# A change to a kernel

A Trainium2 kernel in raw Bass for eight cores. Each change is traced through the code before it is run; then its result is given, and at the end why.

## The inputs

From the reference program:

~~~python
D_MODEL = 1024
BATCH = 1
SEQ = 2048
DEPTH = 1
N_MIXERS = 2
ATTN_HEADS = 16
ATTN_KV_HEADS = 2
ATTN_HEAD_DIM = 64
WINDOW = 128
BLOCK = 128
ATTN_QKV_WIDTH = (ATTN_HEADS + 2 * ATTN_KV_HEADS) * ATTN_HEAD_DIM
MLSTM_HEADS = 8
MLSTM_QK_DIM = 64
MLSTM_V_DIM = 128
CHUNK = 64
MLSTM_IN_WIDTH = MLSTM_HEADS * (2 * MLSTM_QK_DIM + 2 * MLSTM_V_DIM) + 2 * MLSTM_HEADS
D_FF = 2816
CONV_WIDTH = 3
PLE_DIM = 256
LN_EPS = 1e-5
ALPHA = (2.0 * DEPTH) ** 0.25
BETA = (8.0 * DEPTH) ** -0.25
kernel_name = "hybrid_swa_sink_mlstm_convffn_deepnorm"
N_ATTN_LAYERS = _n_layers_of(0)
N_MLSTM_LAYERS = _n_layers_of(1)
_drawn_inputs = setup_inputs
def setup_inputs(seed: int = 0) -> dict:
    key = jax.random.key(seed)
    ks = jax.random.split(key, 24)
    nrm = lambda k, shape: jax.random.normal(k, shape, jnp.float32)
    NA, NM = N_ATTN_LAYERS, N_MLSTM_LAYERS
    f_bias = jnp.broadcast_to(jnp.linspace(3.0, 6.0, MLSTM_HEADS, dtype=jnp.float32), (NM, MLSTM_HEADS))
    mlstm_b_gates = jnp.concatenate(
        [0.1 * nrm(ks[8], (NM, MLSTM_HEADS)), f_bias + 0.1 * nrm(ks[9], (NM, MLSTM_HEADS))], axis=-1)
    return {
        "x": nrm(ks[0], (BATCH, SEQ, D_MODEL)),
        "p": nrm(ks[1], (DEPTH, BATCH, SEQ, PLE_DIM)),
        "attn_w_qkv": nrm(ks[2], (NA, D_MODEL, ATTN_QKV_WIDTH)) * D_MODEL ** -0.5,
        "attn_b_qkv": 0.02 * nrm(ks[3], (NA, ATTN_QKV_WIDTH)),
        "attn_sinks": 0.5 * nrm(ks[4], (NA, ATTN_HEADS)),
        "attn_w_o": nrm(ks[5], (NA, ATTN_HEADS * ATTN_HEAD_DIM, D_MODEL)) * (ATTN_HEADS * ATTN_HEAD_DIM) ** -0.5 * BETA,
        "mlstm_w_in": nrm(ks[6], (NM, D_MODEL, MLSTM_IN_WIDTH)) * D_MODEL ** -0.5,
        "mlstm_b_gates": mlstm_b_gates,
        "mlstm_w_out": nrm(ks[7], (NM, MLSTM_HEADS * MLSTM_V_DIM, D_MODEL)) * (MLSTM_HEADS * MLSTM_V_DIM) ** -0.5 * BETA,
        "ln1_g": 1.0 + 0.02 * nrm(ks[10], (DEPTH, D_MODEL)),
        "ln1_b": 0.02 * nrm(ks[11], (DEPTH, D_MODEL)),
        "ffn_w_up": nrm(ks[12], (DEPTH, D_MODEL, 2 * D_FF)) * D_MODEL ** -0.5,
        "ffn_conv_w": nrm(ks[13], (DEPTH, CONV_WIDTH, 2 * D_FF)) * CONV_WIDTH ** -0.5,
        "ffn_conv_b": 0.02 * nrm(ks[14], (DEPTH, 2 * D_FF)),
        "ffn_w_down": nrm(ks[15], (DEPTH, D_FF, D_MODEL)) * D_FF ** -0.5 * BETA,
        "ple_w": nrm(ks[16], (DEPTH, PLE_DIM, D_MODEL)) * PLE_DIM ** -0.5,
        "ple_gate_w": nrm(ks[17], (DEPTH, D_MODEL, D_MODEL)) * D_MODEL ** -0.5,
        "ple_gate_b": 0.02 * nrm(ks[18], (DEPTH, D_MODEL)),
        "ln2_g": 1.0 + 0.02 * nrm(ks[19], (DEPTH, D_MODEL)),
        "ln2_b": 0.02 * nrm(ks[20], (DEPTH, D_MODEL)),
    }
def setup_inputs(seed=0):
    import zlib
    import numpy as np
    out = dict(_drawn_inputs(seed))
    spreads = {}
    factors = {'attn_b_qkv': 5.879,
     'attn_sinks': 5.822,
     'ln1_g': 2.987,
     'ln1_b': 2.894,
     'ffn_conv_b': 6.984,
     'ple_gate_b': 64.0,
     'ln2_g': 8.07,
     'ln2_b': 8.379}
    for name, (base, spread) in spreads.items():
        noise = np.random.default_rng([zlib.crc32(name.encode()), seed]).standard_normal(out[name].shape)
        drawn = base * np.exp(spread * noise) if base else spread * noise
        out[name] = __import__('jax').numpy.asarray(drawn.astype(out[name].dtype))
    for name, factor in factors.items():
        out[name] = (out[name] * factor).astype(out[name].dtype)
    return out
~~~

## The kernel

This version passes the check below. Parts that the changes do not touch are left out, as marked.

~~~python
from contextlib import ExitStack
import numpy as np
import concourse.bass as bass
from concourse import mybir
F32 = mybir.dt.float32
F32R = mybir.dt.float32r
ALU = mybir.AluOpType
ACT = mybir.ActivationFunctionType
P = 128
CORES = 8
SEQ, D = 2048, 1024
HEADS, KV, HD = 16, 2, 64
PAIRS = HEADS // KV
FF, PLE = 2816, 256
WINDOW, CONV = 128, 3
KT = D // P
NF = FF // P
HALF = 512
TOK = SEQ // CORES
TB = TOK // P
HALO = CONV - 1
NQ = HALO + TOK
NK = WINDOW + NQ
HK = HALO + P
HR = HALO * PAIRS
ALPHA = 2.0 ** 0.25
EPS = 1e-5
# ... lines 28 to 36 stand in the diff
EARLY = KT // 2 + 1
# ... lines 38 to 44 stand in the diff
RESIDUAL = [(half, b, part) for half in range(2) for b in range(2) for part in range(3)]
C_CONV = 0
# ... lines 47 to 50 left out
C_BV = C_BK + 1
C_END = C_BV + 1
# ... lines 53 to 73 stand in the diff
               "uu": lambda i: w_up[2 * i + 1], "d": lambda i: w_down[i]}
    with ExitStack() as ctx:
# ... lines 76 to 85 left out
        def new(name, shape, dt=F32):
            return nc.alloc_sbuf_tensor_at(name, shape, dt, offset=room(size(shape)))
        def share(*tensors):
            place = room(max(sum(size(s) for _, s, _ in ts) for ts in tensors))
            made = []
            for ts in tensors:
                o = place
                for name, shape, dt in ts:
                    made.append(nc.alloc_sbuf_tensor_at(name, shape, dt, offset=o))
                    o += size(shape)
            return made
        raw = [new(f"raw{i}", [P, 1024]) for i in range(RAW)]
        split = [[new(f"w{i}{part}", [P, 1024], F32R) for part in ("h", "l")] for i in range(SPLIT)]
        x_raw = new("x_raw", [P, KT, NK])
        xh, xl, x1h, x1l = share([("xh", [P, KT, NK], F32R), ("xl", [P, KT, NK], F32R)],
                                 [("x1h", [P, KT, NQ], F32R), ("x1l", [P, KT, NQ], F32R)])
        qh, ql, g2_b, b2_b, gelu0, gelu1, acth0, acth1, acth2, acth3, actl0, actl1, actl2, actl3, tap0, tap1 = share(
            [("qh", [P, PAIRS, NQ], F32R), ("ql", [P, PAIRS, NQ], F32R)],
# ... lines 104 to 110 stand in the diff
        xs, x1s, qs, os_ = (xh, xl), (x1h, x1l), (qh, ql), (oh, ol)
        acts = ((acth0, actl0), (acth1, actl1), (acth2, actl2), (acth3, actl3))
# ... lines 113 to 120 left out
        g1_b, b1_b, gate_bb = new("g1_b", [P, D]), new("b1_b", [P, D]), new("gate_bb", [P, D])
        cols, table = new("cols", [P, C_END]), new("table", [P, T_END])
        hal = new("hal", [P, H_END])
        ident, ones = new("ident", [P, P]), new("ones", [P, P])
# ... lines 125 to 127 left out
        rden, rden_b = new("rden", [P, 2, TB, KV]), new("rden_b", [P, 2, TB, KV, HD])
        rdenT = new("rdenT", [P, TOK])
# ... lines 130 to 135 stand in the diff
        hz, hsq = new("hz", [P, KT, HALO]), new("hsq", [P, KT, HALO])
        mhalf = new("mhalf", [P, HALO])
        stats, mv = new("stats", [P, TB, KT, 6]), new("mv", [P, TB, 2])
        rstd, shift = new("rstd", [P, TB, 1]), new("shift", [P, TB, 1])
        bank = [ctx.enter_context(nc.psum_tensor(f"bank{i}", [P, HALF], F32)) for i in range(8)]
        def sem(name):
            return ctx.enter_context(nc.semaphore(name))
# ... lines 143 to 149 left out
        rows1_in, rows2_in = sem("rows1_in"), sem("rows2_in")
        w_hi, w_lo_gp, w_lo_ve, w_used = sem("w_hi"), sem("w_lo_gp"), sem("w_lo_ve"), sem("w_used")
# ... lines 152 to 155 left out
        q_sum, q_hi, q_lo = sem("q_sum"), sem("q_hi"), sem("q_lo")
        qk_ps, logits_ok, exps_ok, rden_ok = sem("qk_ps"), sem("logits_ok"), sem("exps_ok"), sem("rden_ok")
        esink_ok, prob_turned, probT_ok = sem("esink_ok"), sem("prob_turned"), [sem("probT_ok0"), sem("probT_ok1")]
        rden_spread, h_read = sem("rden_spread"), sem("h_read")
        pv_ps, rden_turned, rdenT_ok, o_ok, o_hi, o_lo = (sem("pv_ps"), sem("rden_turned"), sem("rdenT_ok"), sem("o_ok"),
                                                          sem("o_hi"), sem("o_lo"))
        hq_zero, hq_ok = sem("hq_zero"), sem("hq_ok")
# ... lines 163 to 170 stand in the diff
        hz_ps, hz_mean, hz_sq, hz_sum, hz_hi, hz_lo = (sem("hz_ps"), sem("hz_mean"), sem("hz_sq"), sem("hz_sum"), sem("hz_hi"),
                                                        sem("hz_lo"))
        gate_ps, gate_sum, gate_sig, resid, rows1_ok = (sem("gate_ps"), sem("gate_sum"), sem("gate_sig"), sem("resid"),
                                                        sem("rows1_ok"))
        resid_in = sem("resid_in")
        tapg_ok, tapu_ok, convg_ok, gelu_ok = sem("tapg_ok"), sem("tapu_ok"), sem("convg_ok"), sem("gelu_ok")
# ... lines 177 to 191 stand in the diff
            return bank[f % 2 * 2 + (kind == "uu")]
        def added_by(f):
            return sum(part > 0 for _, _, part in RESIDUAL[:max(0, f - SUMS_FROM + 1)])
# ... lines 195 to 200 stand in the diff
            return (w_lo_ve, lows_before(u + 1, True)) if low_on_vector(u) else (w_lo_gp, lows_before(u + 1, False))
        def blocks(w):
            return w[:, :].rearrange("p (k m) -> p k m", k=KT)
        def f32(ap):
            return ap.bitcast(F32)
        block = ctx.enter_context(nc.Block())
        @block.sync
        def _(sp):
            def load(u):
# ... lines 210 to 215 stand in the diff
            def load_early(u, first, end):
                kind, n = ORDER[u]
                s = slice(early_part(u, first).start, early_part(u, end - 1).stop)
                sp.dma_start(raw[u][:, s], weights[kind](n)[:, s]).then_inc(early_in[u][first], 16)
            def load_x(first, end):
                sp.dma_start(x_raw[:, first:end, :], xT[:, first:end, :]).then_inc(x_in[first], 16)
# ... lines 222 to 237 left out
            sp.dma_start(table[:, 0:T_QS], tables[:, 0:T_QS]).then_inc(table_in, 16)
            load(EARLY + 1)
            sp.dma_start(p_raw[:, :, :], pT_in[:, :, :]).then_inc(p_in, 16)
            load(EARLY + 2)
            sp.dma_start(cols[:, 0:C_G1], columns[:, 0:C_G1]).then_inc(conv_in, 16)
            for u in range(EARLY + 3, UNIT["o", 0]):
# ... lines 244 to 249 stand in the diff
            for row, to in ((ln2_g, g2_b), (ln2_b, b2_b)):
                sp.dma_start(to[:, :], row[0, :].partition_broadcast(P)).then_inc(rows2_in, 16)
            for u in range(UNIT["ug", 1], len(ORDER)):
                load(u)
            for i, (b, first, end) in enumerate(OUT_PARTS):
                sp.wait_ge(y_ve, i + 1)
                sp.dma_start(out[b, :, first:end], y[:, b, first:end]).then_inc(stored, 16)
            sp.wait_ge(stored, 16 * len(OUT_PARTS))
        @block.tensor
        def _(pe):
            def mm3(o, a, b, start, stop):
# ... lines 261 to 272 stand in the diff
            def first_units():
                outs = (bank[B_K][:, 0:NK], q_bank(0)[:, 0:NQ], bank[B_V][:, 0:NK])
# ... lines 275 to 286 left out
            def tokens(x, first, n):
                return [lambda k, i=i: x[i][:, k, first:first + n] for i in range(2)]
# ... lines 289 to 313 left out
            def turn_v():
                pe.wait_ge(v_sum, 1)
                pe.wait_ge(ident_ok, 1)
                for i in range(TB + 1):
                    pe.transpose(bank[B_VT][:, i * P:(i + 1) * P], v_tmp[:, HALO + i * P:HALO + (i + 1) * P], ident[:, :])
                pe.transpose(bank[B_VT][0:HALO, HALF - P:HALF], v_tmp[:, 0:HALO], ident[:, :]).then_inc(v_turned, 1)
# ... lines 320 to 325 stand in the diff
                        for h in range(KV):
                            last = pe.transpose(bank[B_PT[b]][:, (2 * kt + h) * P:(2 * kt + h + 1) * P],
                                                prob[:, b, h, kt * P:(kt + 1) * P], ident[:, :])
                    last.then_inc(prob_turned, 1)
            def weigh_v(j):
# ... lines 331 to 338 stand in the diff
                    slots = slice(1, 3) if t == 1 else slice(t * 3 // 2, t * 3 // 2 + 1)
                    for h in range(KV):
# ... lines 341 to 343 left out
            def turn_rden(j):
                pe.wait_ge(rden_spread, j + 1)
                for b in range(TB):
                    last = pe.transpose(bank[B_PV[j % 2]][:, TOK + b * P:TOK + (b + 1) * P],
                                        rden_b[:, j % 2, b].rearrange("p h d -> p (h d)"), ident[:, :])
# ... lines 349 to 355 stand in the diff
                                         hqs[a][h * HD:(h + 1) * HD, :],
                                         ks[e][h * HD:(h + 1) * HD, 0:HK],
                                         start=n == 0, stop=n == 2, skip_group_check=True)
                last.then_inc(h_qk, 1)
            def halo_turn_prob():
                pe.wait_ge(h_exp, 1)
                for h in range(KV):
                    pe.transpose(bank[B_H][:, h * HR:(h + 1) * HR], hprob[0:HR, h, HALO:HK], ident[0:HR, 0:HR])
                for h in range(KV):
                    last = pe.transpose(bank[B_H][0:HALO, (KV + h) * HR:(KV + h + 1) * HR], hprob[0:HR, h, 0:HALO],
                                        ident[0:HR, 0:HR])
                last.then_inc(h_turned, 1)
            def halo_weigh_v():
                pe.wait_ge(h_probT, 1)
                for h in range(KV):
                    s = slice(h * HD, (h + 1) * HD)
                    pe.matmul(bank[B_H][0:HR, TOK + h * HD:TOK + (h + 1) * HD], hprobT[:, h, :], v[:, 0, s], start=True, stop=False,
                              skip_group_check=True)
                    last = pe.matmul(bank[B_H][0:HR, TOK + h * HD:TOK + (h + 1) * HD], hprobT_first[0:HALO, h, :], v_first[0:HALO, s],
                                     start=False, stop=True, skip_group_check=True)
                last.then_inc(h_pv, 1)
            def halo_turn_o():
                pe.wait_ge(h_o, 1)
                pe.transpose(bank[B_H][:, 0:HR], ho[0:HR, :], ident[0:HR, 0:HR]).then_inc(h_oT, 1)
            def embed(i, b, k):
                u = UNIT["p", i]
# ... lines 382 to 389 stand in the diff
                if k == 1:
# ... lines 391 to 413 stand in the diff
            def turn_x1(k):
                if k == 1:
                    pe.wait_ge(ple_ok, 2 * TB - 1)
# ... lines 417 to 495 left out
            for j in range(PAIRS - 1):
# ... lines 497 to 504 left out
                        embed(0, 0, k)
                if j >= 1:
# ... lines 507 to 531 stand in the diff
            turn_x1(0)
            turn_x1(1)
            for k in range(KT):
                gates(k)
# ... lines 536 to 542 stand in the diff
                    halo_mean(hsq[:, :, :])
            pe.wait_ge(hz_lo, 1)
# ... lines 545 to 551 left out
        def _(sc):
            def copy(o, i):
                return sc.activation(o, i, ACT.Copy)
            def high(kind, i):
                u = UNIT[kind, i]
                sc.wait_ge(raw_in[u % RAW], 16 * (u // RAW + (u % RAW >= EARLY)))
                if u >= SPLIT:
                    sc.wait_ge(w_used, u - SPLIT + 1)
                copy(split[u % SPLIT][0][:, :], raw[u % RAW][:, :]).then_inc(w_hi, 1)
# ... lines 561 to 583 left out
            def halo_exps():
                sc.wait_ge(h_max, 1)
                for h in range(KV):
                    sc.activation(hprob[0:HR, h, :], hprob[0:HR, h, :], ACT.Exp, scale=hal[0:HR, H_SLOPE + h:H_SLOPE + h + 1],
                                  bias=hbias[0:HR, h:h + 1], accum_out=hden[0:HR, h:h + 1])
                sc.activation(hesink[0:HR, :], hsmx[0:HR, :], ACT.Exp).then_inc(h_exp, 1)
            def prob_out(j):
                sc.wait_ge(prob_turned, j * TB + 1)
                if j >= 1:
                    sc.wait_ge(pv_ps, j)
# ... lines 594 to 600 stand in the diff
                else:
                    sc.wait_ge(*used("p", i))
                copy(ple[:, b, i * HALF:(i + 1) * HALF], bank[B_PLE[i][b]][:, :]).then_inc(ple_ok, 1)
# ... lines 604 to 624 left out
            for j in range(PAIRS):
# ... lines 626 to 630 left out
                    o_high(j - 2)
                exps(j)
# ... lines 633 to 647 stand in the diff
                if j == PAIRS - 2:
# ... lines 649 to 680 stand in the diff
                    sc.wait_ge(hz_sum, 1)
                    copy(x1h[:, :, 0:HALO], hz[:, :, :]).then_inc(hz_hi, 1)
# ... lines 683 to 720 left out
        def _(ve):
            def own():
                ve.drain()
            def low(kind, i):
                u = UNIT[kind, i]
                w = split[u % SPLIT]
                ve.wait_ge(w_hi, u + 1 - EARLY)
                ve.tensor_tensor(w[1][:, :], raw[u % RAW][:, :], f32(w[0][:, :]), ALU.subtract).then_inc(w_lo_ve, 1)
# ... lines 729 to 742 left out
            def logits(j):
                ve.wait_ge(qk_ps, j + 1)
                if j >= 1:
                    ve.wait_ge(prob_turned, TB * j)
                for b in range(TB):
                    for h in range(KV):
                        last = ve.tensor_tensor_reduce(prob[:, b, h, :], bank[B_QK[h]][:, b * 2 * P:(b + 1) * 2 * P],
                                                       table[:, T_DIST + b * 2 * P:T_DIST + (b + 1) * 2 * P],
                                                       -SLOPES[h * PAIRS + j], nsink_b[:, h, j:j + 1],
                                                       ALU.add, ALU.min, negm[:, j % 2, b, h:h + 1])
                    last.then_inc(logits_ok, 1)
# ... lines 754 to 759 left out
            def prob_out(j):
                ve.wait_ge(prob_turned, j * TB + 2)
                if j >= 1:
                    ve.wait_ge(pv_ps, j)
                ve.tensor_copy(probT[:, 2:4].rearrange("p a h q -> p (a h q)"), bank[B_PT[1]][:, :]).then_inc(probT_ok[1], 1)
            def divide_o(j):
                pv = bank[B_PV[j % 2]]
                ve.wait_ge(rdenT_ok, j + 1)
# ... lines 768 to 774 stand in the diff
                ve.tensor_tensor(xl[:, k, :], x_raw[:, k, :], f32(xh[:, k, :]), ALU.subtract).then_inc(x_lo, 1)
# ... lines 776 to 793 left out
            for j in range(PAIRS):
                if j >= 2:
# ... lines 796 to 801 stand in the diff
                        last = ve.tensor_tensor_reduce(hprob[0:HR, h, :], bank[B_HS[h]][0:HR, 0:HK],
# ... lines 803 to 809 stand in the diff
                    low_o(j - 2)
# ... lines 811 to 818 left out
                if j == PAIRS - 1:
                    own()
                    ve.scalar_tensor_tensor(hbias[0:HR, :], hm[0:HR, :], -1.0, hal[0:HR, H_SLOPE:H_SLOPE + KV],
# ... lines 822 to 893 stand in the diff
                                 cols[:, C_B1 + k:C_B1 + k + 1], ALU.mult, ALU.add).then_inc(x1_sum, 1)
# ... lines 895 to 908 left out
            add_x1(0)
# ... lines 910 to 917 stand in the diff
                    add_x1(k + 2)
# ... lines 919 to 922 left out
            ve.tensor_tensor(x1l[:, :, 0:HALO], hz[:, :, :], f32(x1h[:, :, 0:HALO]), ALU.subtract).then_inc(hz_lo, 1)
# ... lines 924 to 951 left out
                old_taps("ug", 0, f, tapg_ok).then_inc(convg_ok, 1)
                old_taps("uu", 1, f, tapu_ok)
# ... lines 954 to 988 left out
        def _(gp):
            gp.memset(ones[:, :], 1.0 / D).then_inc(ones_ok, 1)
            gp.memset(ident[:, :], 0.0).then_inc(const_ok, 1)
            gp.memset(mhalf[:, :], -0.5)
            for i in range(2):
                last = gp.memset(f32(hqs[i][:, :]), 0.0)
            last.then_inc(hq_zero, 1)
            gp.wait_ge(const_ok, 1)
            gp.affine_select(out=ident[:, :], in_=ident[:, :], compare_op=ALU.not_equal, fill=1.0, base=0,
                             pattern=[[-1, P]], channel_multiplier=1).then_inc(ident_ok, 1)
            def lows(first, end):
                for u in range(first, end):
                    if not low_on_vector(u):
                        w = split[u % SPLIT]
                        gp.wait_ge(w_hi, u + 1 - EARLY)
                        gp.tensor_tensor(w[1][:, :], raw[u % RAW][:, :], f32(w[0][:, :]), ALU.subtract).then_inc(w_lo_gp, 1)
# ... lines 1005 to 1009 left out
            def spread_rden(j):
                gp.wait_ge(rden_ok, j + 1)
                gp.tensor_copy(rden_b[:, j % 2], rden[:, j % 2].unsqueeze(3).to_broadcast([P, TB, KV, HD])).then_inc(rden_spread, 1)
            for j in range(PAIRS - 1):
                spread_rden(j)
                if j < PAIRS - 2:
                    lows(UNIT["q", 3] + j, UNIT["q", 4] + j)
# ... lines 1017 to 1028 stand in the diff
                return ap.unsqueeze(1).to_broadcast([P, KT, HALO])
            lows(UNIT["g", 3], UNIT["g", 5])
            gp.wait_ge(hz_mean, 1)
            gp.tensor_tensor(hz[:, :, :], x_raw[:, :, NK - NQ:NK - TOK], per_token(hmean[:, :]), ALU.subtract)
            gp.drain()
            gp.tensor_tensor(hsq[:, :, :], hz[:, :, :], hz[:, :, :], ALU.mult).then_inc(hz_sq, 1)
# ... lines 1035 to 1041 left out
            gp.drain()
            gp.tensor_tensor(hz[:, :, :], hz[:, :, :], per_block(cols[:, C_B1:C_B1 + KT]), ALU.add)
            gp.drain()
            gp.tensor_scalar(hz[:, :, :], hz[:, :, :], table[:, T_REAL:T_REAL + 1], None, ALU.mult).then_inc(hz_sum, 1)
# ... lines 1046 to 1052 stand in the diff
                gp.tensor_tensor(y[:, b, :], y[:, b, :], b1_b[:, :], ALU.add).then_inc(resid, 1)
                lows(UNIT["d", 2 * b + 1], UNIT["d", 2 * b + 2])
            lows(UNIT["d", 2 * TB], len(ORDER))
            for b in range(TB):
                gp.wait_ge(ln2_var, b + 1)
                inverse_deviation(rstd[:, b, :], mv[:, b, 1:2]).then_inc(ln2_rstd, 1)
def halo_and_tokens(a, core, before):
    first = core * TOK - before
# ... lines 1061 to 1064 left out
def shape_tables(core):
# ... lines 1066 to 1068 left out
    table = np.zeros((P, T_END), np.float32)
# ... lines 1070 to 1074 left out
    for j in range(PAIRS):
        for h in range(KV):
# ... lines 1077 to 1082 stand in the diff
        for j in range(PAIRS):
            for h in range(KV):
# ... lines 1085 to 1087 left out
def kernel(**inputs):
# ... lines 1089 to 1095 left out
    first = np.stack([wkv[0], wq[0], wkv[1]]).reshape(len(FIRST), P, KT // 2, 2, P).transpose(2, 1, 3, 0, 4)
# ... lines 1097 to 1099 left out
    columns = np.concatenate([
        conv.transpose(3, 2, 1, 0).reshape(P, -1), a["ln1_g"][0].reshape(KT, P).T, a["ln1_b"][0].reshape(KT, P).T,
# ... lines 1102 to 1108 stand in the diff
        "w_down": a["ffn_w_down"][0].reshape(NF, P, D),
        "columns": columns,
# ... lines 1111 to 1113 left out
    shared = {name: np.ascontiguousarray(value) for name, value in shared.items()}
    maps = []
    for core in range(CORES):
        table, halo = shape_tables(core)
# ... lines 1118 to 1126 stand in the diff
    build(nc, *args, result)
    done = run_bass_kernel_spmd(nc, maps, core_ids=list(range(CORES)))
    return np.concatenate([r["result"].reshape(TOK, D) for r in done.results], axis=0).reshape(1, SEQ, D)
~~~

## The check

Each version is built for the chip and then run in the instruction-level simulator with its race detector on. The run must end, and the outputs must be finite and agree with the reference within bounds. A version can fail by a data race, a semaphore race, a deadlock, NaN or inf, wrong values, a read of memory that it has not written, or a refusal by the build. The simulator fills memory that was never written with NaN and refuses most reads of bytes that still belong to an earlier tile. The race detector takes semaphore waits and drains, with what follows from them, as order. Queue order serves between TensorE's matmuls and transposes, except in the row-tile case below; on another engine it does not order a compute instruction's write after an earlier compute instruction's read, whatever the distance. It also counts as data races, when nothing orders them, two engines on one PSUM bank and 32-partition quadrant, reads included; two matmuls from different row tiles of one tiling mode into one bank and quadrant; and two Pool instructions in which different Q7 cores both read or both write the same 16 partitions, the cores being counted from each operand's start partition. A wait on an engine's compute instruction covers its earlier compute instructions. Most reads of SBUF or PSUM bytes last written under another tensor's name are refused, padding included.

## Change 1, to the kernel above

~~~diff
--- before.py
+++ after.py
@@ -28,9 +28,10 @@
 MASKED = -1e30
 SLOPES = [2.0 ** (-8.0 * (h + 1) / HEADS) for h in range(HEADS)]
 LATE = 4
+O_FIRST = 4
 FIRST = ("k", "q0", "v")
 ORDER = ([("e", t) for t in range(KT // 2)] + [("q", j) for j in range(1, PAIRS)] + [("p", 0)]
-         + [("o", n) for n in range(KT)] + [("p", 1)] + [("g", k) for k in range(KT)] + [("ug", 0), ("uu", 0)]
+         + [("o", j) for j in range(PAIRS)] + [("p", 1)] + [("g", k) for k in range(KT)] + [("ug", 0), ("uu", 0)]
          + [u for f in range(1, NF - LATE + 1) for u in (("ug", f), ("uu", f), ("d", f - 1))]
          + [u for f in range(NF - LATE + 1, NF) for u in (("ug", f), ("uu", f))] + [("d", f) for f in range(NF - LATE, NF)])
 UNIT = {name: u for u, name in enumerate(ORDER)}
@@ -38,7 +39,7 @@
 X_PARTS = [(0, 1), (1, 2), (2, 4), (4, 6), (6, 7), (7, 8)]
 RAW = 6
 SPLIT = 6
-WARM_START, WARM_LN1 = 16, 5
+WARM_START, WARM_LN1 = 16, 2
 ACTS = LATE
 SUMS_FROM = 6
 OUT_PARTS = [(0, 0, HALF), (0, HALF, D), (1, 0, HALF), (1, HALF, HALF + HALF // 2), (1, HALF + HALF // 2, D)]
@@ -53,21 +54,21 @@
 T_DIST = 0
 T_QS = T_DIST + TB * 2 * P
 T_REAL = T_QS + PAIRS
-T_END = T_REAL + 1
+T_SEL = T_REAL + 1
+T_END = T_SEL + HALO
 H_DIST = 0
 H_SLOPE = H_DIST + HK
 H_INV = H_SLOPE + KV
 H_SINK = H_INV + KV
 H_END = H_SINK + KV
-Z_PARTS = [(0, 4), (4, 6), (6, 7), (7, 8)]
-ZN_PARTS = [(0, 1), (1, 4), (4, 7), (7, 8)]
+ZN_PARTS = [(0, 1), (1, 4), (4, 8)]
 ZN_FIRST = [n for n, _ in ZN_PARTS]
 def low_on_vector(u):
     kind, i = ORDER[u]
-    return (kind == "d" and 1 <= i < NF - LATE) or (kind in ("o", "g") and i % 2 == 1) or (kind, i) == ("ug", 0)
+    return (kind == "d" and 1 <= i < NF - LATE) or (kind in ("o", "g") and i % 2 == 1 and (kind, i) != ("g", 1)) or (kind, i) == ("ug", 0)
 def lows_before(u, vector):
     return sum(low_on_vector(i) == vector for i in range(EARLY, u))
-def build(nc, xT, pT_in, w_first, w_q, w_o, w_ple, w_gate, w_up, w_down, columns, tables, halo_tables, sinks,
+def build(nc, xT, pT_in, w_first, w_q, w_o, w_ple, w_gate, w_up, w_down, x_rows, columns, tables, halo_tables, sinks,
           ln1_g, ln1_b, gate_b, ln2_g, ln2_b, out):
     weights = {"e": lambda i: w_first[i], "q": lambda i: w_q[i - 1], "p": lambda i: w_ple[i],
                "o": lambda i: w_o[i], "g": lambda i: w_gate[i], "ug": lambda i: w_up[2 * i],
@@ -104,7 +105,7 @@
             [("g2_b", [P, D], F32), ("b2_b", [P, D], F32)] + [(f"gelu{i}", [P, TOK], F32) for i in range(2)]
             + [(f"act{part}{i}", [P, TOK], F32R) for part in "hl" for i in range(ACTS)]
             + [(f"tap{i}", [P, TOK], F32) for i in range(2)])
-        oh, ol, zn, gate = share([("oh", [P, PAIRS, NQ], F32R), ("ol", [P, PAIRS, NQ], F32R)],
+        oh, ol, zn, gate = share([("oh", [P, PAIRS, TOK], F32R), ("ol", [P, PAIRS, TOK], F32R)],
                                  [("zn", [P, TB, D], F32), ("gate", [P, TB, D], F32)])
         prob, probT, y = share([("prob", [P, TB, KV, 2 * P], F32), ("probT", [P, 2 * TB, KV, P], F32)],
                                [("y", [P, TB, D], F32)])
@@ -130,6 +131,9 @@
         hprob, hprobT, hprobT_first = new("hprob", [P, KV, HK]), new("hprobT", [P, KV, HR]), new("hprobT_first", [P, KV, HR])
         hqs = [new(f"hq{part}", [P, P], F32R) for part in ("h", "l")]
         ho = new("ho", [P, KV * HD])
+        hoT = new("hoT", [P, PAIRS, HALO])
+        hsum = new("hsum", [P, HALF])
+        x_tok = new("x_tok", [P, TB, D])
         hsink, hm, hbias, hsmx, hesink, hden, hrden = (
             new(n, [P, KV]) for n in ("hsink", "hm", "hbias", "hsmx", "hesink", "hden", "hrden"))
         hmean, hvar = new("hmean", [P, HALO]), new("hvar", [P, HALO])
@@ -163,8 +167,9 @@
         h_qk, h_max, h_exp, h_turned, h_probT = sem("h_qk"), sem("h_max"), sem("h_exp"), sem("h_turned"), sem("h_probT")
         h_pv, h_o, h_oT, h_hi, h_lo = sem("h_pv"), sem("h_o"), sem("h_oT"), sem("h_hi"), sem("h_lo")
         ple_ps, ple_ok = sem("ple_ps"), sem("ple_ok")
-        z_ok, z_turned, z_read, ln1_ok, zn_ve, zn_act = sem("z_ok"), sem("z_turned"), sem("z_read"), sem("ln1_ok"), sem("zn_ve"), \
-            sem("zn_act")
+        o_ps, ln1_ok, zn_ve, zn_act, x_tok_in = sem("o_ps"), sem("ln1_ok"), sem("zn_ve"), sem("zn_act"), sem("x_tok_in")
+        halo_used = sem("halo_used")
+        hsum_ok, hz_turned, hz_ok = sem("hsum_ok"), sem("hz_turned"), sem("hz_ok")
         x1_turned, x1_sum, x1_hi, x1_lo = sem("x1_turned"), sem("x1_sum"), sem("x1_hi"), sem("x1_lo")
         ln1_var, ln1_rstd, ln2_var, ln2_rstd, hz_var, hz_rstd = (sem("ln1_var"), sem("ln1_rstd"), sem("ln2_var"),
                                                                  sem("ln2_rstd"), sem("hz_var"), sem("hz_rstd"))
@@ -177,15 +182,15 @@
         prod_ok, act_hi, act_lo, down_ps = sem("prod_ok"), sem("act_hi"), sem("act_lo"), sem("down_ps")
         y_ve, stored = sem("y_ve"), sem("stored")
         B_Q, B_QK, B_PT, B_PV, B_V, B_VT = (0, 1), (2, 3), (4, 5), (6, 7), 6, 7
-        B_K, B_H, B_HS = B_PT[0], 0, (0, 6)
-        B_O, B_X1, B_PLE, B_HALO = (0, 1), (1, 2), ((1, 1), (2, 3)), 3
+        B_K, B_H, B_HS = B_PT[0], 0, (0, B_PT[1])
+        B_WARM, B_X1, B_PLE, B_HALO = 1, (1, 2), ((1, 1), (2, 0)), 3
         def rows_bank(b, half):
             return 4 + 2 * half + b
         def z_rows(b, n, end=None):
             end = end or n + 1
-            if n == KT - 1:
-                return bank[B_O[0]][:, b * P:(b + 1) * P]
             return bank[rows_bank(b, n // 4)][:, n % 4 * P:(n % 4 + end - n) * P]
+        def halo_sums():
+            return bank[B_HALO][:, HALF // 2:HALF // 2 + KT * HALO].rearrange("p (k t) -> p k t", k=KT)
         def q_bank(j):
             return bank[B_Q[(j + 1) % 2]]
         def up_bank(kind, f):
@@ -195,6 +200,8 @@
         def early_part(u, i):
             width = len(FIRST) * P if ORDER[u][0] == "e" else HALF
             return slice(i * width, (i + 1) * width)
+        def raw_of(u):
+            return raw[u % RAW]
         def used(kind, i):
             return w_used, UNIT[kind, i] + 1
         def low_done(u):
@@ -210,6 +217,8 @@
                 kind, i = ORDER[u]
                 if RAW <= u < RAW + EARLY:
                     sp.wait_ge(early_lo, 2 * (u - RAW + 1))
+                elif u >= RAW and ORDER[u - RAW][0] == "o":
+                    sp.wait_ge(halo_used, 1 + ORDER[u - RAW][1] // O_FIRST)
                 elif u >= RAW:
                     sp.wait_ge(*low_done(u - RAW))
                 sp.dma_start(raw[u % RAW][:, :], weights[kind](i)).then_inc(raw_in[u % RAW], 16)
@@ -244,6 +253,8 @@
                 load(u)
             for row, to in ((ln1_g, g1_b), (ln1_b, b1_b), (gate_b, gate_bb)):
                 sp.dma_start(to[:, :], row[0, :].partition_broadcast(P)).then_inc(rows1_in, 16)
+            for b in range(TB):
+                sp.dma_start(x_tok[:, b, :], x_rows[b]).then_inc(x_tok_in, 16)
             for u in range(UNIT["o", 0], UNIT["ug", 1]):
                 load(u)
             sp.wait_ge(*used("o", 0))
@@ -261,12 +272,10 @@
                 pe.matmul(o, a[0], b[0], start=start, stop=False, skip_group_check=True)
                 pe.matmul(o, a[0], b[1], start=False, stop=False, skip_group_check=True)
                 return pe.matmul(o, a[1], b[0], start=False, stop=stop, skip_group_check=True)
-            def stationary(u, o, x, x_ready=None):
+            def stationary(u, o, x):
                 pe.wait_ge(*low_done(u))
                 w = split[u % SPLIT]
                 for k in range(KT):
-                    if x_ready == o_lo and k == PAIRS - 1:
-                        pe.wait_ge(o_lo, PAIRS)
                     last = mm3(o, [blocks(w[i])[:, k, :] for i in range(2)], [x[i](k) for i in range(2)],
                                k == 0, k == KT - 1)
                 last.then_inc(w_used, 1)
@@ -320,6 +329,8 @@
             def turn_prob(j):
                 for b in range(TB):
                     pe.wait_ge(exps_ok, j * TB + b + 1)
+                    if (j, b) == (PAIRS - 1, 1):
+                        pe.wait_ge(h_read, 1)
                     if j >= 1:
                         pe.wait_ge(probT_ok[b], j)
                     for kt in range(2):
@@ -331,8 +342,6 @@
                 pe.wait_ge(v_ok, 1)
                 if j >= 2:
                     pe.wait_ge(o_lo, j - 1)
-                if j == PAIRS - 2:
-                    pe.wait_ge(h_read, 1)
                 for b in range(TB):
                     pe.wait_ge(probT_ok[b], j + 1)
                 for t, first, end in ((1, 0, TOK), (0, 0, P), (2, P, TOK)):
@@ -349,7 +358,8 @@
                 last.then_inc(rden_turned, 1)
             def halo_scores():
                 pe.wait_ge(hq_ok, 1)
-                pe.wait_ge(o_lo, PAIRS - 3)
+                pe.wait_ge(q_lo, PAIRS)
+                pe.wait_ge(probT_ok[1], PAIRS - 1)
                 for n, (a, e) in enumerate(((0, 0), (0, 1), (1, 0))):
                     for h in range(KV):
                         last = pe.matmul(bank[B_HS[h]][:, 0:HK],
@@ -382,8 +392,8 @@
                 if (b, k) == (0, 0):
                     pe.wait_ge(*low_done(u))
                     pe.wait_ge(p_lo, 1)
-                if k == 0 and (i, b) != (0, 0):
-                    pe.wait_ge(ple_ok, 1 if i == 0 else 2)
+                if (i, b, k) == (0, 1, 0):
+                    pe.wait_ge(ple_ok, 1)
                 w = split[u % SPLIT]
                 last = mm3(bank[B_PLE[i][b]][:, :], [ps_[e][:, k, b * P:(b + 1) * P] for e in range(2)],
                            [w[e][:, k * HALF:(k + 1) * HALF] for e in range(2)], k == 0, k == 1)
@@ -391,23 +401,34 @@
                     last.then_inc(w_used if b == TB - 1 else ple_ps, 1)
             def keep_warm(n):
                 for _ in range(n):
-                    pe.matmul(bank[B_O[1]][:, 0:P], ones[:, :], ones[:, :], start=True, stop=True, skip_group_check=True)
-            def project_o(n):
-                if n == 0:
-                    pe.wait_ge(h_lo, 1)
-                    pe.wait_ge(o_lo, PAIRS - 1)
-                if n == 1:
-                    pe.wait_ge(ple_ok, TB)
-                if n >= 2:
-                    pe.wait_ge(z_ok, n - 1)
-                stationary(UNIT["o", n], bank[B_O[n % 2]][:, 0:NQ], tokens(os_, 0, NQ), o_lo)
-            def turn_z(n):
-                pe.wait_ge(z_ok, n + 1)
-                if n == Z_PARTS[1][1]:
-                    pe.wait_ge(z_read, 2)
-                for b in range(TB):
-                    last = pe.transpose(z_rows(b, n), x_raw[:, n, NK - TOK + b * P:NK - TOK + (b + 1) * P], ident[:, :])
-                last.then_inc(z_turned, 1)
+                    pe.matmul(bank[B_WARM][:, 0:P], ones[:, :], ones[:, :], start=True, stop=True, skip_group_check=True)
+            def project_o(j, b, half, last_use):
+                u = UNIT["o", j]
+                pe.wait_ge(*low_done(u))
+                pe.wait_ge(o_lo, PAIRS if half or j >= O_FIRST else j + 1)
+                w = split[u % SPLIT]
+                last = mm3(bank[rows_bank(b, half)][:, :], [os_[i][:, j, b * P:(b + 1) * P] for i in range(2)],
+                           [w[i][:, half * HALF:(half + 1) * HALF] for i in range(2)], j == 0, j == PAIRS - 1)
+                if last_use:
+                    last.then_inc(w_used, 1)
+                return last
+            def project_halo(first, end):
+                pe.wait_ge(h_lo, 1)
+                for j in range(first, end):
+                    w = raw_of(UNIT["o", j])
+                    for half in range(2):
+                        g = (j % 2 * 2 + half) * 32
+                        last = pe.matmul(bank[B_HALO][g:g + HALO, :], hoT[:, j, :], w[:, half * HALF:(half + 1) * HALF],
+                                         start=j < 2, stop=j >= PAIRS - 2, skip_group_check=True)
+                last.then_inc(halo_used, 1)
+            def turn_halo():
+                pe.wait_ge(hsum_ok, 1)
+                for k in range(KT):
+                    for i in range(2):
+                        g = (2 * i + k // 4) * 32
+                        last = pe.matmul(halo_sums()[:, k, :], hsum[g:g + HALO, k % 4 * P:(k % 4 + 1) * P],
+                                         table[g:g + HALO, T_SEL:T_SEL + HALO], start=i == 0, stop=i == 1, skip_group_check=True)
+                last.then_inc(hz_turned, 1)
             def wait_normalised(part):
                 pe.wait_ge(zn_ve, part + 1)
                 pe.wait_ge(zn_act, part + 1)
@@ -507,25 +528,39 @@
                     weigh_v(j - 1)
                     turn_rden(j - 1)
                 turn_prob(j)
+            scores(PAIRS - 1)
             halo_scores()
-            scores(PAIRS - 1)
             embed(0, 1, 0)
             weigh_v(PAIRS - 2)
             turn_rden(PAIRS - 2)
             turn_prob(PAIRS - 1)
-            halo_turn_prob()
             embed(0, 1, 1)
-            halo_weigh_v()
             weigh_v(PAIRS - 1)
-            halo_turn_o()
-            turn_rden(PAIRS - 1)
-            for n in range(KT):
-                project_o(n)
-                if n >= 1:
-                    turn_z(n - 1)
+            for j in range(O_FIRST):
+                for b in range(TB):
+                    project_o(j, b, 0, False)
+                if j == 0:
+                    halo_turn_prob()
+                    turn_rden(PAIRS - 1)
+                elif j == 1:
+                    halo_weigh_v()
+                elif j == 2:
+                    halo_turn_o()
+            project_halo(0, O_FIRST)
+            for j in range(O_FIRST):
+                for b in range(TB):
+                    project_o(j, b, 1, b == TB - 1)
+            for b in range(TB):
+                for half in range(2):
+                    if (b, half) == (TB - 1, 1):
+                        project_halo(O_FIRST, PAIRS)
+                    for j in range(O_FIRST, PAIRS):
+                        last = project_o(j, b, half, (b, half) == (TB - 1, 1))
+                    if (b, half) != (TB - 1, 1):
+                        last.then_inc(o_ps, 1)
             embed(1, 0, 0)
-            turn_z(KT - 1)
             embed(1, 0, 1)
+            turn_halo()
             for k in range(2):
                 embed(1, 1, k)
             keep_warm(WARM_LN1)
@@ -536,7 +571,7 @@
                 if k + 2 < KT:
                     turn_x1(k + 2)
                 if k == 0:
-                    pe.wait_ge(ple_ok, 2 * TB)
+                    pe.wait_ge(hz_ok, 1)
                     halo_mean(x_raw[:, :, NK - NQ:NK - TOK])
                 if k == 2:
                     pe.wait_ge(hz_sq, 1)
@@ -594,7 +629,7 @@
                 copy(probT[:, 0:2].rearrange("p a h q -> p (a h q)"), bank[B_PT[0]][:, :]).then_inc(probT_ok[0], 1)
             def o_high(j):
                 sc.wait_ge(o_ok, j + 1)
-                copy(oh[:, j, HALO:NQ], bank[B_PV[j % 2]][:, 0:TOK]).then_inc(o_hi, 1)
+                copy(oh[:, j, :], bank[B_PV[j % 2]][:, 0:TOK]).then_inc(o_hi, 1)
             def ple_out(i, b):
                 if b == 0:
                     sc.wait_ge(ple_ps, i + 1)
@@ -633,15 +668,17 @@
                 if j + 1 < PAIRS:
                     q_high(j + 1)
                 else:
+                    prob_out(PAIRS - 1)
                     halo_exps()
-                    prob_out(PAIRS - 1)
                 exp_sink(j)
                 if j + 3 < PAIRS:
                     high("q", j + 3)
                 elif j + 3 == PAIRS:
                     high("p", 0)
-                else:
-                    high("o", j + 2 - PAIRS)
+                elif j == PAIRS - 2:
+                    high("o", 0)
+                if j == PAIRS - 2:
+                    high("o", 1)
                 if j == 1:
                     sc.wait_ge(p_in, 16)
                     copy(ps_[0][:, :, :], p_raw[:, :, :]).then_inc(p_hi, 1)
@@ -649,32 +686,36 @@
                     ple_out(0, 0)
             rden_out(PAIRS - 2)
             o_high(PAIRS - 2)
-            sc.wait_ge(h_oT, 1)
-            copy(oh[:, :, 0:HALO], bank[B_H][:, 0:HR].rearrange("p (t j) -> p j t", t=HALO)).then_inc(h_hi, 1)
+            for n in range(2, 3):
+                high("o", n)
             rden_out(PAIRS - 1)
             o_high(PAIRS - 1)
             ple_out(0, 1)
-            for n in range(2, KT):
+            high("o", 3)
+            sc.wait_ge(h_oT, 1)
+            copy(hoT[:, :, :], bank[B_H][:, 0:HR].rearrange("p (t j) -> p j t", t=HALO)).then_inc(h_lo, 1)
+            for n in range(4, PAIRS):
                 high("o", n)
             high("p", 1)
-            for k in range(3):
-                high("g", k)
-            ple_out(1, 0)
+            high("g", 0)
+            sc.wait_ge(*used("o", PAIRS - 1))
             sc.wait_ge(ln1_ok, 1)
             def normalise_z(part):
                 n, end = ZN_PARTS[part]
-                if part == len(ZN_PARTS) - 1:
-                    sc.wait_ge(zn_ve, part + 1)
-                sc.activation(zn[:, 1, n * P:end * P], z_rows(1, n, end), ACT.Identity, scale=rstd[:, 1, :],
-                              bias=shift[:, 1, :]).then_inc(zn_act, 1)
-            normalise_z(0)
-            normalise_z(1)
+                sc.activation(zn[:, 0, n * P:end * P], z_rows(0, n, end), ACT.Identity, scale=rstd[:, 0, :],
+                              bias=shift[:, 0, :]).then_inc(zn_act, 1)
+            for part in range(2):
+                normalise_z(part)
+            sc.wait_ge(halo_used, 2)
+            copy(hsum[:, :], bank[B_HALO][:, :]).then_inc(hsum_ok, 1)
+            high("g", 1)
+            ple_out(1, 0)
+            normalise_z(2)
             ple_out(1, 1)
+            high("g", 2)
             for k in range(KT):
                 sc.wait_ge(x1_sum, k + 1)
                 copy(x1h[:, k, HALO:NQ], bank[B_X1[k % 2]][:, 0:TOK]).then_inc(x1_hi, 1)
-                if k in (0, 1):
-                    normalise_z(k + 2)
                 if k + 3 < KT:
                     high("g", k + 3)
                 if k == KT - 2:
@@ -768,7 +809,7 @@
                 ve.tensor_tensor(pv[:, 0:TOK], pv[:, 0:TOK], rdenT[:, :], ALU.mult).then_inc(o_ok, 1)
             def low_o(j):
                 ve.wait_ge(o_hi, j + 1)
-                ve.tensor_tensor(ol[:, j, HALO:NQ], bank[B_PV[j % 2]][:, 0:TOK], f32(oh[:, j, HALO:NQ]),
+                ve.tensor_tensor(ol[:, j, :], bank[B_PV[j % 2]][:, 0:TOK], f32(oh[:, j, :]),
                                  ALU.subtract).then_inc(o_lo, 1)
             for k in range(KT):
                 ve.wait_ge(x_hi, k + 1)
@@ -796,6 +837,7 @@
                     divide_o(j - 2)
                 if j >= 1:
                     prob_out(j - 1)
+                logits(j)
                 if j == PAIRS - 1:
                     ve.wait_ge(h_qk, 1)
                     for h in range(KV):
@@ -803,7 +845,6 @@
                                                        hal[0:HR, H_DIST:H_DIST + HK], 1.0, hsink[0:HR, h:h + 1],
                                                        ALU.add, ALU.max, hm[0:HR, h:h + 1])
                     last.then_inc(h_read, 1)
-                logits(j)
                 if j + 1 < PAIRS:
                     add_q(j + 1)
                 if j >= 2:
@@ -822,72 +863,66 @@
                                             ALU.mult, ALU.mult)
                     own()
                     ve.tensor_tensor(hsmx[0:HR, :], hal[0:HR, H_SINK:H_SINK + KV], hbias[0:HR, :], ALU.add).then_inc(h_max, 1)
-                    ve.wait_ge(h_turned, 1)
-                    ve.tensor_copy(hprobT[:, :, :].rearrange("p h r -> p (h r)"), bank[B_H][:, 0:KV * HR])
-                    ve.tensor_copy(hprobT_first[0:HALO, :, :].rearrange("p h r -> p (h r)"),
-                                   bank[B_H][0:HALO, KV * HR:2 * KV * HR]).then_inc(h_probT, 1)
+                    low("o", 1)
                     prob_out(PAIRS - 1)
                 inverse(j)
+            divide_o(PAIRS - 2)
+            low_o(PAIRS - 2)
             ve.wait_ge(h_exp, 1)
             ve.tensor_tensor(hden[0:HR, :], hden[0:HR, :], hesink[0:HR, :], ALU.add)
             own()
             ve.reciprocal(hrden[0:HR, :], hden[0:HR, :])
-            own()
+            ve.wait_ge(h_turned, 1)
+            ve.tensor_copy(hprobT[:, :, :].rearrange("p h r -> p (h r)"), bank[B_H][:, 0:KV * HR])
+            ve.tensor_copy(hprobT_first[0:HALO, :, :].rearrange("p h r -> p (h r)"),
+                           bank[B_H][0:HALO, KV * HR:2 * KV * HR]).then_inc(h_probT, 1)
+            divide_o(PAIRS - 1)
+            low_o(PAIRS - 1)
+            low("o", 3)
             ve.wait_ge(h_pv, 1)
             ve.tensor_tensor(ho[0:HR, :].rearrange("r (h d) -> r h d", h=KV),
                              bank[B_H][0:HR, TOK:TOK + KV * HD].rearrange("r (h d) -> r h d", h=KV),
                              hrden[0:HR, :].unsqueeze(2).to_broadcast([HR, KV, HD]), ALU.mult).then_inc(h_o, 1)
-            divide_o(PAIRS - 2)
-            low_o(PAIRS - 2)
-            ve.wait_ge(h_hi, 1)
-            ve.tensor_tensor(ol[:, :, 0:HALO], bank[B_H][:, 0:HR].rearrange("p (t j) -> p j t", t=HALO),
-                             f32(oh[:, :, 0:HALO]), ALU.subtract).then_inc(h_lo, 1)
-            divide_o(PAIRS - 1)
-            low_o(PAIRS - 1)
-            low("o", 1)
             def ln_stats(b, part, src):
                 return ve.bn_stats(stats[:, b, part, :], src)
-            def ln1_stats(first, end):
-                for b in range(TB):
-                    for n in range(first, end):
-                        last = ln_stats(b, n, z_rows(b, n))
-                return last
             def ln_var(b, parts):
                 return ve.bn_aggr(mv[:, b, :], stats[:, b, 0:parts, :])
             def ln_shift(b):
                 return ve.scalar_tensor_tensor(shift[:, b, :], mv[:, b, 0:1], -1.0, rstd[:, b, :], ALU.mult, ALU.mult)
-            for n in range(KT):
-                if n in (KT - 2, KT - 1):
-                    first, end = Z_PARTS[n - KT + 2]
-                    ve.wait_ge(z_turned, end)
-                    ln1_stats(first, end).then_inc(z_read, 1)
-                ve.wait_ge(*used("o", n))
-                ve.scalar_tensor_tensor(x_raw[:, n, NK - NQ:NK], x_raw[:, n, NK - NQ:NK], ALPHA, bank[B_O[n % 2]][:, 0:NQ],
-                                        ALU.mult, ALU.add).then_inc(z_ok, 1)
-                if n % 2 == 0 and n + 3 < KT:
-                    low("o", n + 3)
-                if n == 1:
-                    ve.wait_ge(rows1_in, 16 * 3)
-                    ve.tensor_scalar(g1_b[:, :], g1_b[:, :], ALPHA, None, ALU.mult)
-                    ve.tensor_scalar(b1_b[:, :], b1_b[:, :], ALPHA, None, ALU.mult).then_inc(rows1_ok, 1)
-                if n == 5:
-                    low("g", 1)
-            for n, end in Z_PARTS[2:]:
-                ve.wait_ge(z_turned, end)
-                ln1_stats(n, end)
-            own()
+            low("o", 5)
+            ve.wait_ge(rows1_in, 16 * 3)
+            ve.tensor_scalar(g1_b[:, :], g1_b[:, :], ALPHA, None, ALU.mult)
+            ve.tensor_scalar(b1_b[:, :], b1_b[:, :], ALPHA, None, ALU.mult).then_inc(rows1_ok, 1)
+            low("o", 7)
+            ve.wait_ge(x_tok_in, 16 * TB)
             for b in range(TB):
-                ln_var(b, KT)
-            own()
-            ve.tensor_scalar(rstd[:, :, 0], mv[:, :, 1], EPS, None, ALU.add).then_inc(ln1_var, 1)
-            ve.wait_ge(ln1_rstd, 1)
-            ln_shift(1).then_inc(ln1_ok, 1)
+                for half in range(2):
+                    if (b, half) == (TB - 1, 1):
+                        ve.wait_ge(*used("o", PAIRS - 1))
+                    else:
+                        ve.wait_ge(o_ps, 2 * b + half + 1)
+                    z = bank[rows_bank(b, half)][:, :]
+                    ve.scalar_tensor_tensor(z, x_tok[:, b, half * HALF:(half + 1) * HALF], ALPHA, z, ALU.mult, ALU.add)
+                    own()
+                    ln_stats(b, half, z)
+                own()
+                ln_var(b, 2)
+                own()
+                ve.tensor_scalar(rstd[:, b, :], mv[:, b, 1:2], EPS, None, ALU.add).then_inc(ln1_var, 1)
+                if b == 0:
+                    ve.wait_ge(ln1_rstd, 1)
+                    ln_shift(0).then_inc(ln1_ok, 1)
+            ve.wait_ge(ln1_rstd, 2)
             def normalise_z(part):
                 n, end = ZN_PARTS[part]
-                ve.tensor_scalar(zn[:, 0, n * P:end * P], z_rows(0, n, end), mv[:, 0, 0:1], rstd[:, 0, :],
+                ve.tensor_scalar(zn[:, 1, n * P:end * P], z_rows(1, n, end), mv[:, 1, 0:1], rstd[:, 1, :],
                                  ALU.subtract, ALU.mult).then_inc(zn_ve, 1)
             normalise_z(0)
             normalise_z(1)
+            def halo_z():
+                halo = x_raw[:, :, NK - NQ:NK - TOK]
+                ve.wait_ge(hz_turned, 1)
+                ve.scalar_tensor_tensor(halo, halo, ALPHA, halo_sums(), ALU.mult, ALU.add).then_inc(hz_ok, 1)
             def add_x1(k):
                 ve.wait_ge(x1_turned, k + 1)
                 ve.tensor_scalar(bank[B_X1[k % 2]][:, 0:TOK], bank[B_X1[k % 2]][:, 0:TOK], cols[:, C_G1 + k:C_G1 + k + 1],
@@ -910,8 +945,8 @@
             add_x1(1)
             low_x1(0)
             normalise_z(2)
-            normalise_z(3)
             low_x1(1)
+            halo_z()
             for k in range(KT):
                 halo_ln1(k)
                 if k + 2 < KT:
@@ -1017,12 +1052,13 @@
                 if j == 1:
                     gp.wait_ge(p_hi, 1)
                     gp.tensor_tensor(ps_[1][:, :, :], p_raw[:, :, :], f32(ps_[0][:, :, :]), ALU.subtract).then_inc(p_lo, 1)
-            gp.wait_ge(h_max, 1)
             lows(UNIT["o", 0], UNIT["o", 1])
             spread_rden(PAIRS - 1)
-            lows(UNIT["o", 1], UNIT["g", 3])
-            gp.wait_ge(ln1_var, 1)
-            gp.tensor_tensor(rstd[:, :, 0], rstd[:, :, 0], mhalf[:, 0:TB], ALU.pow).then_inc(ln1_rstd, 1)
+            lows(UNIT["o", 1], UNIT["g", 1])
+            for b in range(TB):
+                gp.wait_ge(ln1_var, b + 1)
+                gp.tensor_tensor(rstd[:, b, :], rstd[:, b, :], mhalf[:, 0:1], ALU.pow).then_inc(ln1_rstd, 1)
+            lows(UNIT["g", 1], UNIT["g", 3])
             def per_block(ap):
                 return ap.unsqueeze(2).to_broadcast([P, KT, HALO])
             def per_token(ap):
@@ -1046,7 +1082,7 @@
             gp.wait_ge(rows1_ok, 1)
             lows(UNIT["ug", 0], UNIT["d", 0])
             for b in range(TB):
-                gp.wait_ge(zn_act if b else zn_ve, len(ZN_PARTS))
+                gp.wait_ge(zn_ve if b else zn_act, len(ZN_PARTS))
                 gp.tensor_tensor(y[:, b, :], zn[:, b, :], g1_b[:, :], ALU.mult)
                 lows(UNIT["d", 2 * b], UNIT["d", 2 * b + 1])
                 gp.drain()
@@ -1077,6 +1113,8 @@
             table[h * HD:(h + 1) * HD, T_QS + j] = HD ** -0.5 / SLOPES[h * PAIRS + j]
     table[:, T_REAL] = core > 0
     halo = np.zeros((HR, H_END - KV), np.float32)
+    for row in range(P):
+        table[row, T_SEL + row % HALO] = 1.0
     for t in range(HALO):
         d = P + t - np.arange(HK)
         halo[t * PAIRS:(t + 1) * PAIRS, H_DIST:H_DIST + HK] = np.where((d >= 0) & (d < WINDOW), -d, MASKED)
@@ -1102,7 +1140,7 @@
         bq.transpose(0, 2, 1).reshape(P, PAIRS), bkv.T], axis=1)
     shared = {
         "w_first": first.reshape(KT // 2, P, -1), "w_q": wq[1:],
-        "w_o": a["attn_w_o"][0].reshape(KV, PAIRS, HD, KT, P).transpose(3, 0, 2, 1, 4).reshape(KT, P, D),
+        "w_o": a["attn_w_o"][0].reshape(KV, PAIRS, HD, D).transpose(1, 0, 2, 3).reshape(PAIRS, P, D),
         "w_ple": a["ple_w"][0].reshape(2, P, 2, HALF).transpose(2, 1, 0, 3).reshape(2, P, D),
         "w_gate": a["ple_gate_w"][0].reshape(KT, P, D),
         "w_up": a["ffn_w_up"][0].reshape(KT, P, 2, NF, P).transpose(3, 2, 1, 0, 4).reshape(2 * NF, P, D),
@@ -1118,9 +1156,9 @@
         sinks = np.concatenate([heads.T] * HALO, axis=0)
         maps.append({
             "xT": feature_blocks(halo_and_tokens(x, core, NK - TOK)), "pT": feature_blocks(halo_and_tokens(p, core, 0)),
-            "tables": table, "halo_tables": np.ascontiguousarray(np.concatenate([halo, sinks], axis=1)), **shared})
+            "x_rows": np.ascontiguousarray(x[core * TOK:(core + 1) * TOK].reshape(TB, P, D)), "tables": table, "halo_tables": np.ascontiguousarray(np.concatenate([halo, sinks], axis=1)), **shared})
     nc = bacc.Bacc("TRN2", target_bir_lowering=False, num_devices=1)
-    names = ["xT", "pT", "w_first", "w_q", "w_o", "w_ple", "w_gate", "w_up", "w_down", "columns", "tables", "halo_tables", "sinks",
+    names = ["xT", "pT", "w_first", "w_q", "w_o", "w_ple", "w_gate", "w_up", "w_down", "x_rows", "columns", "tables", "halo_tables", "sinks",
              "ln1_g", "ln1_b", "gate_b", "ln2_g", "ln2_b"]
     args = [nc.dram_tensor(n, maps[0][n].shape, F32, kind="ExternalInput").ap() for n in names]
     result = nc.dram_tensor("result", (TB, P, D), F32, kind="ExternalOutput").ap()
~~~

### Trace

Step 1. The hunks in order.
- `ORDER`: the "o" units become head-pair row blocks. `O_FIRST = 4` and `WARM_LN1` 2.
- Tables: `T_SEL` adds 2 columns. `Z_PARTS` goes, and `ZN_PARTS` has three parts.
- `low_on_vector`: g1 moves to Pool.
- Buffers: `oh`/`ol` shrink to TOK. New are `hoT`, `hsum` and `x_tok`.
- Semaphores: `o_ps`, `halo_used`, `hsum_ok`, `hz_turned`, `hz_ok` and `x_tok_in` come; `z_*` go.
- Banks: `B_HS = (0, 5)`, `B_PLE = (.., (2, 0))`, `halo_sums()` in bank 3, columns 256 to 271.
- Sync: raw reuse after "o" waits on `halo_used`; `x_tok` is loaded.
- TensorE: `project_o` writes banks 4 to 7, `project_halo` and `turn_halo` write bank 3, and the halo attention is reordered.
- ScalarE, VectorE, Pool: orders move, LN1 runs per token block, and ScalarE normalises b=0.
- Host: `T_SEL` rows, the `w_o` layout, `x_rows`.

Step 2. Unit numbers: e is 0..3, q1..q7 is 4..10, p0 is 11, o0..o7 is 12..19, p1 is 20, g0 is 21. `high("o", 1)` has u=13 and waits `w_used` 8, which is q4. `high("o", 5)` waits 12, which is p0, given by `embed(0, 1, 1)`. `high("o", 6)` waits 13, which is o0, given in the first half=1 loop. That loop follows `project_halo(0, O_FIRST)`, which waits `h_lo`. ScalarE gives `h_lo` before its loop over o4..o7. No cycle here.

Step 3. Raw slots: can a slot be refilled while `project_halo` still has to read it? o0 is in slot 12 % 6 = 0 and unit 18 refills it after `halo_used` 1; o3's slot is refilled by g0 on the same value. g1 (u=22) takes o4's slot after `1 + 4 // 4 = 2`. The first `project_halo` covers j 0..3 and the second j 4..7. By then TensorE has waited each unit's `low_done`, so the low-part reads are covered too. The order holds.

Step 4. Halo scores now use banks 0 and 5. Bank 5 was last read by `prob_out(6)`, closed by `pe.wait_ge(probT_ok[1], PAIRS - 1)`. Bank 0 is q7's, closed by `q_lo` PAIRS. Before `turn_prob(7)` rewrites bank 5, `pe.wait_ge(h_read, 1)` stands in front of b=1. VectorE runs `logits(7)` and then waits `h_qk`; TensorE issues `scores(7)` and then `halo_scores()`. These agree. In `halo_scores` the two K=64 row tiles, h=0 and h=1, go to different banks.

Step 5. Could the halo chain deadlock? VectorE: `divide_o(6)`, `h_turned`, `h_probT`, `divide_o(7)`, `low("o", 3)`, `h_pv`. TensorE: project j=0, `halo_turn_prob`, `turn_rden(7)`, j=1, `halo_weigh_v`, j=2, `halo_turn_o`, j=3. For j=1 it needs `low("o", 1)`, done before `prob_out(7)`. `halo_weigh_v` needs `h_probT`, given earlier. o3's low part comes before VectorE's `h_pv` wait and does not need j=3. Each wait has an earlier producer.

Step 6. Banks 4 to 7 for `project_o`: banks 4 and 5 hold prob transposes, read before `probT_ok` reaches 8, which `weigh_v(7)` waits for. Half 1 takes banks 6 and 7 after `o_lo` PAIRS, so both divisions are over. The accumulation of j 0..7 starts once at j=0 in each bank; no other `start` falls in these banks between j=3 and j=4.

Step 7. `project_halo`: outputs at `g = (j % 2 * 2 + half) * 32`, so j=0 gives 0 and 32, j=1 gives 64 and 96, and j=6, 7 repeat them with stop. K is 128 for all, so these are different column tiles in one full row tile, each in its own quadrant. `start=j < 2` clears each quadrant once. Bank 3 was read by `logits(7)`, covered through `exps_ok`. `hoT` is filled for all eight j before `h_lo`.

Step 8. `copy(hsum[:, :], bank[B_HALO][:, :])` reads all 128 partitions, but the projection writes only two per quadrant. Are the others unwritten? Bank 3 held the scores of head 1, `[:, b*2*P:(b+1)*2*P]`, which cover all 512 columns on 128 partitions, so finite bytes stand there. Only rows g and g+1 are used afterwards.

Step 9. `turn_halo` waits `hsum_ok` and then issues, for each k and i:
`g = (2 * i + k // 4) * 32`, stationary `hsum[g:g + HALO, ...]`, moving `table[g:g + HALO, ...]`, output `halo_sums()[:, k, :]`.
K is 2 rows starting at partition g, so the row tile is the 32-row tile at g. k=0, i=0 runs at row tile 0 and k=0, i=1 at row tile 64. Both write bank 3, columns 256..257, partitions 0..127. k=4 uses row tiles 32 and 96 and k=7 the same pair, always in bank 3 on all four quadrants.

Step 10. Does anything order row tile 0 against row tile 64? The loop holds no wait; the only `then_inc` is `hz_turned` after the last matmul. Queue order does not serve across row tiles of one tiling mode that write one bank and quadrant. The Trainium skill's page "PSUM — Partial Sum Buffer" states that two TensorE writes from different row tiles of one tiling mode into one bank and quadrant raise a collision, and at one or two fp32 columns give silently wrong sums. Here each matmul has exactly two columns and M=128, so all are of one tiling mode. The `start=i == 0` then `stop=i == 1` pair even accumulates across the two tiles. This is a data race by the check's own list, with no data-dependent condition.

Step 11. Could an earlier rule refuse it? Starts 0, 32, 64 and 96 are legal tile positions, and stationary and moving operands start on the same partition. SBUF grows by 64 + 2048 + 8192 bytes per partition at most, less any saving; the base total is left out, so no sum is formed. The load of `table` past `T_QS` is also left out.

Step 12. LN1: VectorE waits `o_ps` 1, 2, 3 and then `used("o", 7)`. `own()` stands before each statistic and aggregate. ScalarE writes `zn` over `oh` after `used("o", PAIRS - 1)`. ScalarE reads banks 4 and 6 while VectorE works on 5 and 7. `embed(1, 0)` takes bank 2, read by `logits(7)`; `embed(1, 1)` takes bank 0, whose reader gave `h_lo`. `turn_x1` takes bank 1 after `ple_ok` 2, implied because ScalarE reads bank 1 before it gives `h_lo`. These stay clean.

Step 13. Ranking: the row-tile conflict in `turn_halo` occurs on every schedule, since nothing orders the tiles. The checks on waits, slots and banks before it found no earlier stop. An unseen space refusal is the only competitor that could come first. The forecast is a data race, in bank 3 between the i=0 and i=1 matmuls of `turn_halo`.

Verdict before the run: it fails with a data race (chance of passing: 6 in 100).

### Result

The version failed with a data race.

~~~text
PsumBankConflict: PSUM bank conflict (core 0): PE WRITE(bank3) and the earlier PE WRITE(bank3) both use PSUM bank 3, partitions 0-31, and nothing orders them: the earlier instruction is PE instruction #630 and engine PE is only synchronized with PE instructions through #623. PSUM collision: two Tensor Engine matmuls from different row tiles (stationary operands at SBUF partitions 0 and 64, tiling mode 32x128) write the same PSUM bank quadrant (partitions 0-127 and 0-127) without ordering. The PE array runs different row tiles of one tiling mode concurrently; on trn2 this is NRT error 1004 (PSUM_COLLISION) at 4 or more fp32 columns per matmul and silently wrong sums at 1-2 columns.
Prior Instruction I-1201 :  PE Matmult wait:S[hsum_ok]>=1 out=[dt.float32@bank3_set+256:[[512, 128], [1, 2]]] in=[dt.float32@table_108_set+521:[[523, 2], [1, 2]], dt.float32@hsum_128_set:[[512, 2], [1, 128]]] start_tensor_calc=True stop_tensor_calc=False tile_size=(32, 128) tile_position=(0, 0) 
Current Instruction I-1202 :  PE Matmult out=[dt.float32@bank3_set+256:[[512, 128], [1, 2]]] in=[dt.float32@table_108_set+33993:[[523, 2], [1, 2]], dt.float32@hsum_128_set+32768:[[512, 2], [1, 128]]] start_tensor_calc=False stop_tensor_calc=True tile_size=(32, 128) tile_position=(64, 0) 
~~~

## Trying a fix

Steps 9 and 10 found this fault: PE instructions I-1201 and I-1202 are the k=0 matmuls for i=0 and i=1 in `turn_halo`, with stationary slices of `hsum` at partitions 0 and 64, both in bank 3. The repair must put all sixteen matmuls in one full row tile.

~~~diff
--- before.py
+++ after.py
@@ -427,6 +427,6 @@
                     for i in range(2):
                         g = (2 * i + k // 4) * 32
-                        last = pe.matmul(halo_sums()[:, k, :], hsum[g:g + HALO, k % 4 * P:(k % 4 + 1) * P],
-                                         table[g:g + HALO, T_SEL:T_SEL + HALO], start=i == 0, stop=i == 1, skip_group_check=True)
+                        last = pe.matmul(halo_sums()[:, k, :], hsum[:, k % 4 * P:(k % 4 + 1) * P],
+                                         ident[:, g:g + HALO], start=i == 0, stop=i == 1, skip_group_check=True)
                 last.then_inc(hz_turned, 1)
             def wait_normalised(part):
~~~

With 128 contraction rows every matmul uses the same row tile, so queue order serves. Columns g and g+1 of `ident` select exactly rows g and g+1 of `hsum`; the i pair still adds even and odd head pairs. The new risk is that the unused rows are now multiplied by zero: they hold finite old scores of bank 3, so they add nothing. No space or semaphore changes. A later fault hidden by this one, in left-out lines, is the main remaining doubt. Chance of passing: 82 in 100.

The patched version passed the check.

The run confirms that a shared row tile removes the race, with values inside the bounds; the patched version was not run on a chip. The patch cures the fault with no wait added. It leaves `T_SEL` unread. "must" is too strong: waits between the tiles would also serve. "finite old scores" omits six unused rows per matmul, which hold projection sums.

## Why change 1 failed

The rule is that queue order between TensorE instructions does not serve across row tiles of one tiling mode that write one PSUM bank and quadrant. It comes from the check and from the Trainium skill's PSUM page. Before the change, halo tokens went through `project_o` with the others, in full-height matmuls, so no sum was taken over two-row slices at varying partitions.

A chip would be harmed: the PSUM page and the message both give silently wrong sums at 1-2 columns.

The trace in hindsight. The forecast was right, and by the right cause. Step 9 worked out the row tiles, and step 10 decided it by finding no wait between them.

The first result settles that the build accepted the kernel, so step 11's open space question is closed. The patched version leaves `turn_prob`, `project_o` and the LN1 order unchanged and passes, so steps 2 to 6 and 12 missed no fault that the check shows. Step 11 rested on left-out lines for the base total and the table load.

To carry over. When a new matmul contracts over fewer than 128 partitions, work out its row tile. Then check that no two different row tiles of one tiling mode write one PSUM bank and quadrant without a wait or an explicit drain between them, accumulation pairs included.
